# Output-projection weight staging for the last token block, deferred sums of squares for blocks 2 and 3, and an earlier start on the second MLP weight group

A Trainium2 kernel in Tile, reviewed for correctness before it was run.

## The reference

~~~python
import jax, jax.numpy as jnp
from jax import lax
import numpy as np
D_MODEL = 1024
BATCH = 1
SEQ = 2048
DEPTH = 1
PLE_DIM = 256
MIX_WIDTH = D_MODEL
GDN_WIDTH = MIX_WIDTH // 2
HGRN_WIDTH = MIX_WIDTH - GDN_WIDTH
HEAD_DIM = 128
GDN_HEADS = GDN_WIDTH // HEAD_DIM
HGRN_HEADS = HGRN_WIDTH // HEAD_DIM
CONV_WIDTH = 4
GDN_CHUNK = 64
HGRN_CHUNK = 16
D_FF = 4 * D_MODEL
EPS = 1e-6
OFF_GDN_QKV = 0
OFF_GDN_Z = OFF_GDN_QKV + 3 * GDN_WIDTH
OFF_GDN_A = OFF_GDN_Z + GDN_WIDTH
OFF_GDN_B = OFF_GDN_A + GDN_HEADS
OFF_HG_F = OFF_GDN_B + GDN_HEADS
OFF_HG_I = OFF_HG_F + HGRN_WIDTH
OFF_HG_Q = OFF_HG_I + HGRN_WIDTH
OFF_HG_G = OFF_HG_Q + HGRN_WIDTH
IN_COLS = OFF_HG_G + HGRN_WIDTH
kernel_name = 'hymba_gdn_hgrn2_sandwich_ple'
def rms_norm(x, w):
    xf = x.astype(jnp.float32)
    xf = xf * lax.rsqrt(jnp.mean(xf * xf, axis=-1, keepdims=True) + EPS)
    return (xf * w.astype(jnp.float32)).astype(x.dtype)
def gated_head_norm(o, w, z):
    o = o * lax.rsqrt(jnp.mean(o * o, axis=-1, keepdims=True) + EPS)
    return o * w.astype(jnp.float32) * jax.nn.silu(z)
def l2norm(t):
    return t * lax.rsqrt(jnp.sum(t * t, axis=-1, keepdims=True) + EPS)
def causal_depthwise_conv(x, w):
    k_w = w.shape[0]
    xp = jnp.pad(x, ((0, 0), (k_w - 1, 0), (0, 0)))
    return lax.conv_general_dilated(xp, w[:, None, :], window_strides=(1,), padding='VALID',
                                    dimension_numbers=('NWC', 'WIO', 'NWC'),
                                    feature_group_count=x.shape[-1])
def gated_delta_rule_chunked(q, k, v, g, beta):
    bsz, t_len, nh, dk = q.shape
    dv = v.shape[-1]
    c = GDN_CHUNK
    n = t_len // c
    q = q * (dk ** -0.5)
    q, k, v = (t.transpose(0, 2, 1, 3).reshape(bsz, nh, n, c, t.shape[-1]) for t in (q, k, v))
    g, beta = (t.transpose(0, 2, 1).reshape(bsz, nh, n, c) for t in (g, beta))
    gc = jnp.cumsum(g, axis=-1)
    causal = jnp.tril(jnp.ones((c, c), bool))
    strict = jnp.tril(jnp.ones((c, c), bool), -1)
    decay = jnp.exp(jnp.where(causal, gc[..., :, None] - gc[..., None, :], -jnp.inf))
    k_beta = k * beta[..., None]
    v_beta = v * beta[..., None]
    lmat = jnp.einsum('bhncd,bhnsd->bhncs', k_beta, k) * decay
    a_mat = jnp.eye(c, dtype=jnp.float32) + jnp.where(strict, lmat, 0.0)
    solve = lambda rhs: lax.linalg.triangular_solve(a_mat, rhs, left_side=True, lower=True,
                                                    unit_diagonal=True)
    u = solve(v_beta)
    w = solve(k_beta * jnp.exp(gc)[..., None])
    qk = jnp.einsum('bhncd,bhnsd->bhncs', q, k) * decay
    qg = q * jnp.exp(gc)[..., None]
    k_tail = k * jnp.exp(gc[..., -1:] - gc)[..., None]
    chunk_decay = jnp.exp(gc[..., -1])
    xs = tuple(jnp.moveaxis(t, 2, 0) for t in (u, w, qk, qg, k_tail, chunk_decay))
    def step(s, inp):
        u_n, w_n, qk_n, qg_n, kt_n, cd_n = inp
        v_new = u_n - jnp.einsum('bhcd,bhde->bhce', w_n, s)
        o = jnp.einsum('bhcd,bhde->bhce', qg_n, s) + jnp.einsum('bhcs,bhse->bhce', qk_n, v_new)
        s = s * cd_n[..., None, None] + jnp.einsum('bhcd,bhce->bhde', kt_n, v_new)
        return s, o
    s0 = jnp.zeros((bsz, nh, dk, dv), jnp.float32)
    _, o = lax.scan(step, s0, xs)
    return o.transpose(1, 0, 3, 2, 4).reshape(bsz, t_len, nh, dv)
def hgrn2_chunked(q, k, v, log_f):
    bsz, t_len, nh, dk = q.shape
    dv = v.shape[-1]
    c = HGRN_CHUNK
    n = t_len // c
    to_chunks = lambda t: jnp.moveaxis(t.reshape(bsz, n, c, nh, t.shape[-1]), 1, 0)
    bc = jnp.cumsum(to_chunks(log_f), axis=2)
    causal = jnp.tril(jnp.ones((c, c), bool))[None, :, :, None, None]
    def step(s, inp):
        q_n, k_n, v_n, b_n = inp
        pair = jnp.exp(jnp.where(causal, b_n[:, :, None] - b_n[:, None, :], -jnp.inf))
        att = jnp.einsum('bihd,bjhd,bijhd->bhij', q_n, k_n, pair)
        o = jnp.einsum('bhij,bjhe->bihe', att, v_n) + jnp.einsum('bihd,bhde->bihe', q_n * jnp.exp(b_n), s)
        b_last = b_n[:, -1]
        s = s * jnp.exp(b_last)[..., None] + jnp.einsum('bjhd,bjhe->bhde',
                                                         k_n * jnp.exp(b_last[:, None] - b_n), v_n)
        return s, o
    s0 = jnp.zeros((bsz, nh, dk, dv), jnp.float32)
    _, o = lax.scan(step, s0, (to_chunks(q), to_chunks(k), to_chunks(v), bc))
    return jnp.moveaxis(o, 0, 1).reshape(bsz, t_len, nh, dv)
def setup_inputs(seed: int = 0) -> dict:
    key = jax.random.key(seed)
    ks = jax.random.split(key, 20)
    f32 = jnp.float32
    nrm = lambda k, shape, scale: scale * jax.random.normal(k, shape, f32)
    gain = lambda k, shape: 1.0 + 0.02 * jax.random.normal(k, shape, f32)
    return {
        'x': jax.random.normal(ks[0], (BATCH, SEQ, D_MODEL), f32),
        'p': jax.random.normal(ks[1], (DEPTH, BATCH, SEQ, PLE_DIM), f32),
        'pre_mix_norm': gain(ks[2], (DEPTH, D_MODEL)),
        'w_in': nrm(ks[3], (DEPTH, D_MODEL, IN_COLS), D_MODEL ** -0.5),
        'gdn_conv': nrm(ks[4], (DEPTH, CONV_WIDTH, 3 * GDN_WIDTH), CONV_WIDTH ** -0.5),
        'gdn_a_log': jnp.log(jax.random.uniform(ks[5], (DEPTH, GDN_HEADS), f32, 1.0, 16.0)),
        'gdn_dt_bias': nrm(ks[6], (DEPTH, GDN_HEADS), 0.1),
        'gdn_norm': gain(ks[7], (DEPTH, HEAD_DIM)),
        'hgrn_lb_logits': nrm(ks[8], (DEPTH, HGRN_WIDTH), 1.0),
        'hgrn_norm': gain(ks[9], (DEPTH, HEAD_DIM)),
        'w_out': nrm(ks[10], (DEPTH, MIX_WIDTH, D_MODEL), MIX_WIDTH ** -0.5),
        'post_mix_norm': gain(ks[11], (DEPTH, D_MODEL)),
        'pre_mlp_norm': gain(ks[12], (DEPTH, D_MODEL)),
        'w_mlp_up': nrm(ks[13], (DEPTH, D_MODEL, D_FF), D_MODEL ** -0.5),
        'w_mlp_down': nrm(ks[14], (DEPTH, D_FF, D_MODEL), D_FF ** -0.5),
        'post_mlp_norm': gain(ks[15], (DEPTH, D_MODEL)),
        'w_ple_proj': nrm(ks[16], (DEPTH, PLE_DIM, D_MODEL), PLE_DIM ** -0.5),
        'ple_norm': gain(ks[17], (DEPTH, D_MODEL)),
        'w_ple_gate': nrm(ks[18], (DEPTH, D_MODEL, D_MODEL), D_MODEL ** -0.5),
    }
def reference(x, p, pre_mix_norm, w_in, gdn_conv, gdn_a_log, gdn_dt_bias, gdn_norm,
              hgrn_lb_logits, hgrn_norm, w_out, post_mix_norm, pre_mlp_norm, w_mlp_up,
              w_mlp_down, post_mlp_norm, w_ple_proj, ple_norm, w_ple_gate):
    f32 = jnp.float32
    bsz, t_len, _ = x.shape
    lb_cum = jnp.cumsum(jax.nn.softmax(hgrn_lb_logits.astype(f32), axis=0), axis=0)
    lower_bounds = lb_cum - lb_cum[0:1]
    h = x
    for i in range(DEPTH):
        hn = rms_norm(h, pre_mix_norm[i])
        proj = jnp.einsum('btd,dc->btc', hn, w_in[i]).astype(f32)
        qkv = proj[..., OFF_GDN_QKV:OFF_GDN_Z]
        z_gdn = proj[..., OFF_GDN_Z:OFF_GDN_A].reshape(bsz, t_len, GDN_HEADS, HEAD_DIM)
        a_gdn = proj[..., OFF_GDN_A:OFF_GDN_B]
        b_gdn = proj[..., OFF_GDN_B:OFF_HG_F]
        f_pre = proj[..., OFF_HG_F:OFF_HG_I].reshape(bsz, t_len, HGRN_HEADS, HEAD_DIM)
        i_hg = proj[..., OFF_HG_I:OFF_HG_Q].reshape(bsz, t_len, HGRN_HEADS, HEAD_DIM)
        q_hg = proj[..., OFF_HG_Q:OFF_HG_G].reshape(bsz, t_len, HGRN_HEADS, HEAD_DIM)
        g_hg = proj[..., OFF_HG_G:IN_COLS].reshape(bsz, t_len, HGRN_HEADS, HEAD_DIM)
        qkv = jax.nn.silu(causal_depthwise_conv(qkv, gdn_conv[i].astype(f32)))
        q_a, k_a, v_a = jnp.split(qkv, 3, axis=-1)
        q_a = l2norm(q_a.reshape(bsz, t_len, GDN_HEADS, HEAD_DIM))
        k_a = l2norm(k_a.reshape(bsz, t_len, GDN_HEADS, HEAD_DIM))
        v_a = v_a.reshape(bsz, t_len, GDN_HEADS, HEAD_DIM)
        beta = jax.nn.sigmoid(b_gdn)
        g_dec = -jnp.exp(gdn_a_log[i].astype(f32)) * jax.nn.softplus(a_gdn + gdn_dt_bias[i].astype(f32))
        o_a = gated_delta_rule_chunked(q_a, k_a, v_a, g_dec, beta)
        o_a = gated_head_norm(o_a, gdn_norm[i], z_gdn)
        lb = lower_bounds[i].reshape(HGRN_HEADS, HEAD_DIM)
        log_f = jnp.logaddexp(jax.nn.log_sigmoid(f_pre), jnp.log(lb) + jax.nn.log_sigmoid(-f_pre))
        k_b = (1.0 - lb) * jax.nn.sigmoid(-f_pre)
        o_b = hgrn2_chunked(jax.nn.silu(q_hg), k_b, i_hg, log_f)
        o_b = gated_head_norm(o_b, hgrn_norm[i], g_hg)
        mix = jnp.concatenate([o_a.reshape(bsz, t_len, GDN_WIDTH),
                               o_b.reshape(bsz, t_len, HGRN_WIDTH)], axis=-1).astype(h.dtype)
        mix_out = jnp.einsum('btc,cd->btd', mix, w_out[i])
        h = h + rms_norm(mix_out, post_mix_norm[i])
        u = jnp.einsum('btd,df->btf', rms_norm(h, pre_mlp_norm[i]), w_mlp_up[i])
        y = jnp.einsum('btf,fd->btd', jnp.square(jax.nn.relu(u)), w_mlp_down[i])
        h = h + rms_norm(y, post_mlp_norm[i])
        e = rms_norm(jnp.einsum('bte,ed->btd', p[i], w_ple_proj[i]), ple_norm[i])
        gate = jax.nn.sigmoid(jnp.einsum('btd,de->bte', h, w_ple_gate[i]))
        h = h + e * gate
    return h
_drawn_inputs = setup_inputs
def setup_inputs(seed=0):
    import zlib
    import numpy as np
    out = dict(_drawn_inputs(seed))
    spreads = {}
    factors = {'gdn_a_log': 4.188,
     'gdn_dt_bias': 8.0,
     'gdn_norm': 21.2,
     'hgrn_norm': 15.867,
     'post_mix_norm': 10.544,
     'pre_mlp_norm': 14.339,
     'post_mlp_norm': 18.501,
     'ple_norm': 36.394}
    for name, (base, spread) in spreads.items():
        noise = np.random.default_rng([zlib.crc32(name.encode()), seed]).standard_normal(out[name].shape)
        drawn = base * np.exp(spread * noise) if base else spread * noise
        out[name] = __import__('jax').numpy.asarray(drawn.astype(out[name].dtype))
    for name, factor in factors.items():
        out[name] = (out[name] * factor).astype(out[name].dtype)
    return out
~~~

## The kernel before

This version passed the check below.

Parts that the change does not touch are left out, as marked.

~~~python
from contextlib import ExitStack
from functools import partial
import numpy as np
import concourse.bass as bass
import concourse.tile as tile
from concourse import mybir
from concourse._compat import with_exitstack
F32 = mybir.dt.float32
F32R = mybir.dt.float32r
BF16 = mybir.dt.bfloat16
U32 = mybir.dt.uint32
AF = mybir.ActivationFunctionType
ALU = mybir.AluOpType
AX = mybir.AxisListType
PSUM = bass.MemoryType.PSUM
DRAM = bass.MemoryType.DRAM
P = 128
T = 2048
D = 1024
KD = D // P
QT = 512
NQ = T // QT
NC = QT // P
FF = 4096
PLE = 256
EPS = 1e-6
LEVELS = (1, 2, 4, 8, 16, 32, 64)
SB = 32
NB = P // SB
GR = P // (NC * NB)
GC = SB // GR
R_PREMIX, R_POSTMIX, R_PREMLP, R_POSTMLP, R_PLE = 0, 8, 16, 24, 32
R_GNORM, R_HNORM, R_LB, R_CONV = 40, 41, 42, 46
N_ROWS = R_CONV + 48
C_IDENT, C_NEG, C_UNIT, C_MASK = 0, 1, 3, 4
N_CONST = C_MASK + len(LEVELS)
OUT_STEPS = (1, 5) + tuple(range(7, 15)) + (15, 25)
MLP_STEPS = (1, 5) + tuple(range(7, 25, 2))
A_STEPS = ((3, 6, 7, 8, 9, 10, 12, 14) + tuple(range(16, 24)) + (24, 26, 28, 30, 32, 34, 36)
           + tuple(o for c in range(38, 50, 3) for o in (c, c + 1.5, c + 2))
           + (50, 52, 54, 56, 57, 58, 60, 61))
I_STEPS = (22,)
B_STEPS = (24, 26, 28, 30, 32, 34, 36, 38, 40, 42, 43, 44, 45, 46, 48, 50, 52, 53, 54, 56, 57)
A_AHEAD = (-8, -6)
A_LAST = (A_STEPS[:16] + (24, 25, 27, 28, 29, 30, 31) + tuple(range(32, 44))
          + (44, 46, 48, 49, 50, 51, 53, 54))
B_LAST = tuple(range(24, 38)) + (39, 41, 42, 43, 44, 46, 47)
LAST = 44
# ... lines 49 to 64 left out
def trunk(ctx, tc, x, xT, pT, vecs, w_in, w_ab, gdn_a_log, gdn_dt_bias, w_out, w_up, w_down,
          w_ple, w_gate, consts, out):
    nc = tc.nc
    V, S, G, PE = nc.vector, nc.scalar, nc.gpsimd, nc.tensor
    c0 = ctx.enter_context(tc.tile_pool(name="c0", bufs=1))
    ra = ctx.enter_context(tc.tile_pool(name="ra", bufs=10))
    wctx = ctx.enter_context(ExitStack())
    wp = wctx.enter_context(tc.tile_pool(name="wp", bufs=3, side="right"))
    st = ctx.enter_context(tc.tile_pool(name="st", bufs=2))
    cp = ctx.enter_context(tc.tile_pool(name="cp", bufs=1))
    ones = cp.tile([P, P], F32R, name="ones")
    sm = ctx.enter_context(tc.tile_pool(name="sm", bufs=3))
    sm.tile([P, 16], F32, tag="pad", name="pad", bufs=1)
    dr = ctx.enter_context(tc.tile_pool(name="dr", bufs=1, space=DRAM))
    pm = ctx.enter_context(tc.tile_pool(name="pm", bufs=2, space=PSUM))
    pp = ctx.enter_context(tc.tile_pool(name="pp", bufs=4, space=PSUM))
    ph = pp
    po = ctx.enter_context(tc.tile_pool(name="po", bufs=2, space=PSUM))
    def bank(name, pool=None):
        return (pool or pm).tile([P, QT], F32, tag="ps", name=name)
# ... lines 85 to 87 left out
    cm = mixers.enter_context(tc.tile_pool(name="cm", bufs=1))
    cst = cm.tile([P, N_CONST, P], F32, name="cst")
    rows = cp.tile([N_ROWS, P], F32, name="rows")
    dec = c0.tile([4, 2], F32, name="dec")
# ... lines 92 to 95 left out
    cols = cp.tile([P, N_ROWS], F32, name="cols")
    ple_w = c0.tile([P, KD], F32, name="ple_w")
# ... lines 98 to 100 left out
    lb = c0.tile([P, 4], F32, name="lb")
    lb1 = c0.tile([P, 4], F32, name="lb1")
    ha = c0.tile([P, 4], F32, name="ha")
    hna = c0.tile([P, 4], F32, name="hna")
    hb = c0.tile([P, 4], F32, name="hb")
    nexpa = c0.tile([4, 1], F32, name="nexpa")
# ... lines 107 to 121 left out
    mhalf = c0.tile([P, NC], F32, name="mhalf")
    V.memset(mhalf, -0.5)
    one = cm.tile([P, P], F32, name="one")
    V.memset(one, 1.0)
    V.tensor_copy(ones, one)
    def rsqrt(v):
        G.tensor_tensor(v, v, mhalf, ALU.pow)
    def split(t, eng, raw):
        S.activation(t[:, 0], raw, AF.Copy)
        eng.tensor_tensor(t[:, 1], raw, t[:, 0], ALU.subtract)
    def weights(name, src, k=KD):
        w = wp.tile([P, 2, k, P], F32R, tag="whl", name=f"w_{name}")
        raw = wp.tile([P, k, P], F32, tag="raw", name=f"raw_{name}", bufs=2)
# ... lines 135 to 138 left out
    def keep(key, w):
        c = dr.tile([P, 2 * KD * P], F32, name=f"cache_{key}")
        nc.sync.dma_start(c, w.bitcast(F32).rearrange("p h k n -> p (h k n)"))
        cached[key] = c
    def reload(key, name):
        w = wp.tile([P, 2, KD, P], F32R, tag="whl", name=f"w_{name}")
# ... lines 145 to 155 left out
    def operand(pool, src, name, scale=None, rsb=None, raw=None, stage=None):
        if raw is None:
            raw = stage.tile([P, QT], F32, tag="ld", name=f"raw_{name}", bufs=2)
# ... lines 159 to 161 left out
        t = pool.tile([P, 2, QT], F32R, tag="ring", name=name)
# ... lines 163 to 169 left out
    def squares(acc, src, k, name, eng=V):
        if acc is None:
            acc = st.tile([P, QT], F32, tag="acc", name=f"acc_{name}", bufs=3)
            S.activation(acc, src, AF.Square)
        else:
            sq = st.tile([P, QT], F32, tag="sq", name=f"sq_{name}_{k}", bufs=1)
# ... lines 176 to 178 left out
    def spread(m, name):
        rd = dr.tile([1, QT], F32, name=f"rd_{name}")
        nc.sync.dma_start(rd.rearrange("o (p n) -> (o p) n", n=NC), m)
        return rd
    def spread_load(rd, name, pool=None, tag="rsb", bufs=2):
        rsb = (pool or st).tile([P, QT], F32, tag=tag, name=f"rsb_{name}", bufs=bufs)
# ... lines 185 to 193 left out
    mixd = [[dr.tile([P, QT], F32, name=f"mixd{q}_{k}") for k in range(KD)] for q in range(NQ)]
    h1d = [[dr.tile([P, QT], F32, name=f"h1d{q}_{k}") for k in range(KD)] for q in range(NQ)]
    h2d = [[dr.tile([P, QT], F32, name=f"h2d{q}_{k}") for k in range(KD)] for q in range(NQ)]
    ed = [[dr.tile([P, QT], F32, name=f"ed{q}_{k}") for k in range(KD)] for q in range(NQ)]
    ple_r = [None] * NQ
    def norm_steps(acc, scale, eps, name, done, pool=None):
        hl = st.tile([P, 2, QT], F32R, tag="hl", name=f"hl_{name}", bufs=1)
        split(hl, V, acc)
        yield
        ps = bank(f"nrm_{name}", pool or pp)
        PE.matmul(ps, ones, hl[:, 0, :], start=True, stop=False)
        PE.matmul(ps, ones, hl[:, 1, :], start=False, stop=True)
        row = acc[0:1, :]
        S.activation(row, ps[0:1, :], AF.Copy)
        sd = dr.tile([1, QT], F32, name=f"sd_{name}")
        nc.sync.dma_start(sd, row)
        yield
        m = sm.tile([P, NC], F32, tag="m", name=f"m_{name}")
# ... lines 212 to 216 left out
        rd = dr.tile([1, QT], F32, name=f"rd_{name}")
        nc.sync.dma_start(rd.rearrange("o (p n) -> (o p) n", n=NC), m)
        done(rd)
    def stage_ple(i, name):
        raw = wp.tile([P, KD, P], F32, tag="raw", name=f"raw_{name}", bufs=2)
        nc.sync.dma_start(raw.rearrange("p (d k) n -> p d k n", k=2),
                          w_ple[4 * i : 4 * i + 4].rearrange("d p k n -> p d k n"))
        def ready(eng):
            w = wp.tile([P, 2, KD, P], F32R, tag="whl", name=f"w_{name}")
            for half in range(2):
                sl = slice(half * KD // 2, (half + 1) * KD // 2)
                split(w[:, :, sl], eng, raw[:, sl])
            return w
        return ready
    def embed_tile(q, d, w, pt, accs, pool, bufs):
        ps = bank(f"mme_{q}_{d}")
        project(ps, w[:, :, 2 * (d % 4) : 2 * (d % 4) + 2], pt)
        e = pool.tile([P, QT], F32, tag="ld", name=f"e{q}_{d}", bufs=bufs)
        S.activation(e, ps, AF.Copy)
        accs[q] = squares(accs[q], ps, d, f"e{q}")
        return lambda: nc.sync.dma_start(ed[q][d], e)
    ctx.enter_context(tc.manual_schedule(engines={mybir.EngineType.PE}))
# ... lines 239 to 244 left out
    def mix_operands(q):
        xin[q] = []
        for k in range(KD):
            t = next_pool().tile([P, 2, QT], F32R, tag="ring", name=f"mixT{q}_{k}")
            nc.sync.dma_start(plain(t), mixd[q][k])
            split_in_place(t)
            xin[q].append(t)
            yield
    order = [(q, d) for q in range(NQ) for d in range(KD)]
    staged_out, ready, RAW = {}, {}, 3
    def stage_out(j):
        if j < len(order) and order[j][0] < RAW:
            raw = wp.tile([P, KD, P], F32, tag="raw", name=f"raw_out{j}", bufs=2)
            nc.sync.dma_start(raw, w_out[order[j][1]])
            staged_out[j] = raw
    def ready_out(j):
        if j >= len(order):
            return
        if j not in staged_out:
            ready[j] = reload(f"out{order[j][1]}", f"out{j}")
            return
        ready[j] = wp.tile([P, 2, KD, P], F32R, tag="whl", name=f"w_out{j}")
        split(ready[j], V, staged_out.pop(j))
        if order[j][0] == 0:
            keep(f"out{order[j][1]}", ready[j])
    clock, agenda = [0], {}
    def tick():
        for gen in agenda.pop(clock[0], ()):
            next(gen, None)
        clock[0] += 1
    def half():
        for gen in agenda.pop(clock[0] - 0.5, ()):
            next(gen, None)
    with ExitStack() as ectx:
        es = ectx.enter_context(tc.tile_pool(name="es", bufs=1))
        with tc.manual_schedule(engines={mybir.EngineType.SP}):
            ple0 = stage_ple(0, "plea0")
            praw = [es.tile([P, 2, QT], F32, name=f"praw{q}") for q in range(2)]
            nc.sync.dma_start(praw[0], pT[:, tok(0)].rearrange("(k p) t -> p k t", p=P))
            rows4 = x[tok(0), :].rearrange("(p c) d -> p c d", c=NC)
            xs = es.tile([P, NC, D], F32, name="xs")
# ... lines 286 to 293 left out
            xraw = es.tile([P, KD, QT], F32, name="xraw")
# ... lines 295 to 300 left out
            ss = c0.tile([P, NC], F32, tag="ss", name="ss_x0", bufs=2)
            for c in range(NC):
                S.activation(xs[:, c], xs[:, c], AF.Square, accum_out=ss[:, c : c + 1])
            V.tensor_scalar(ss, ss, 1.0 / D, EPS, ALU.mult, ALU.add)
            rsqrt(ss)
            stores = []
# ... lines 307 to 314 left out
            for d, q in [(d, 1) for d in range(4)] + [(d, q) for d in range(4, KD) for q in range(2)]:
                stores.append(embed_tile(q, d, ple[d // 4], pts[q], accs, es, 6))
                stores.pop(0)()
                if len(xts[0]) < KD:
                    k = len(xts[0])
                    xts[0].append(operand(ra, None, f"xt0_{k}", col(R_PREMIX + k), rsb, raw=xraw[:, k]))
            for f in stores:
                f()
    with mixers as mctx:
        mp = mctx.enter_context(tc.tile_pool(name="mp", bufs=1))
        m2 = mctx.enter_context(tc.tile_pool(name="m2", bufs=2))
        def flat(t):
            return t.rearrange("p a b -> p (a b)")
        def mt(name, tag, bufs=1, shape=(P, NC, P)):
            return mp.tile(list(shape), F32, tag=tag, name=name, bufs=bufs)
        hist = mp.tile([P, 12, 3], F32, name="hist")
        bound = mp.tile([P, 12, 3], F32, name="bound")
        V.memset(bound, 0.0)
        um = {lev: mp.tile([P, NC // 2, P], F32, name=f"um{lev}") for lev in (5, 6)}
        part = {lev: mp.tile([P, NC // 2, P], F32, name=f"part{lev}") for lev in (5, 6)}
        xt_full = mp.tile([P, NC, P], F32, name="xt_full")
# ... lines 336 to 338 left out
        for h in range(8):
            s0 = mp.tile([P, P], F32, tag=f"S{h}", name=f"S{h}_0", bufs=2)
            V.memset(s0, 0.0)
            state[h] = s0
        def x_scale(q):
            ss2 = sm.tile([P, 2, NC], F32, tag="ss2", name=f"ss2_x{q}")
            rows4 = x[tok(q), :].rearrange("(p c) d -> p c d", c=NC)
            halves, loaded = [(c, a) for c in range(NC) for a in range(2)], []
            for i in range(len(halves) + 1):
                if i < len(halves):
                    c, a = halves[i]
                    t = m2.tile([P, QT], F32, tag="ld", name=f"xs{q}_{c}_{a}", bufs=2)
# ... lines 351 to 357 left out
            ss = c0.tile([P, NC], F32, tag="ss", name=f"ss_x{q}", bufs=2)
# ... lines 359 to 363 left out
        def stage(name, src, k=KD):
            raw = wp.tile([P, k, P], F32, tag="raw", name=f"raw_{name}", bufs=2)
            nc.sync.dma_start(raw, src)
            def ready():
                w = wp.tile([P, 2, k, P], F32R, tag="whl", name=f"w_{name}")
# ... lines 369 to 371 left out
        def decays(ps, q):
            gb = mt(f"gb_{q}", "gb", 1, (36, QT))
            sp = m2.tile([4, QT], F32, tag="tmp", name=f"sp_{q}")
            se = m2.tile([4, QT], F32, tag="th", name=f"se_{q}")
# ... lines 376 to 386 left out
            gd = dr.tile([4, QT], F32, name=f"gd{q}")
# ... lines 388 to 397 left out
            gcol = sm.tile([P, NC, 36], F32, tag="gcol", name=f"gcol_{q}", bufs=2)
# ... lines 399 to 401 left out
        def boundary():
            w = cols[:, R_CONV : R_CONV + 36].rearrange("p (t j) -> p t j", t=3)
            V.tensor_tensor(bound, hist, w[:, 0, :, None].broadcast_to([P, 12, 3]), ALU.mult)
            for tap, n in ((1, 2), (2, 1)):
                t = sm.tile([P, 12, n], F32, tag="bt", name=f"bt{tap}", bufs=1)
                V.tensor_tensor(t, hist[:, :, tap:], w[:, tap, :, None].broadcast_to([P, 12, n]), ALU.mult)
                V.tensor_tensor(bound[:, :, :n], bound[:, :, :n], t, ALU.add)
        def conv_silu(ps, j, name, tag, bufs, back):
            acc = m2.tile([P, QT], F32, tag="tmp", name=f"acc_{name}")
# ... lines 411 to 416 left out
            y = m2.tile([P, QT], F32, tag=tag, name=f"y_{name}", bufs=bufs)
# ... lines 418 to 438 left out
        def gate(ps, name):
            zt = m2.tile([P, QT], F32, tag="zt", name=f"zt_{name}", bufs=4)
            S.activation(zt, ps, AF.Silu)
            return zt
        def finish(q, h, pso, zt, extra, eps, n):
            og = st.tile([P, QT], F32, tag="late", name=f"og_{n}")
            sq = st.tile([P, QT], F32, tag="acc", name=f"osq_{n}", bufs=3)
# ... lines 446 to 460 left out
        def gdn_mixer(q, h, live):
# ... lines 462 to 468 left out
            cd = sm.tile([P, NC], F32, tag="cd", name=f"cd_{n}")
            tail = sm.tile([P, NC], F32, tag="tail", name=f"tail_{n}")
# ... lines 471 to 481 left out
            ssk = sm.tile([P, NC], F32, tag="ssk", name=f"ssk_{n}")
            rk = sm.tile([P, NC], F32, tag="rk", name=f"rk_{n}")
            cc = sm.tile([P, NC], F32, tag="cc", name=f"cc_{n}")
            ncc = sm.tile([P, NC], F32, tag="ncc", name=f"ncc_{n}")
            inv = sm.tile([P, NC], F32, tag="inv", name=f"inv_{n}")
            psk = turned(kT, f"k{n}", pp)
            ktail = mt(f"kt_{n}", "ktail", 2)
            for c in range(NC):
                junk = m2.tile([P, P], BF16, tag="jk", name=f"jk_{n}_{c}")
# ... lines 491 to 504 left out
            q2 = m2.tile([P, QT], F32, tag="q2", name=f"q2_{n}")
# ... lines 506 to 528 left out
            ud = dr.tile([NC, NB, SB, SB], F32, name=f"ud_{n}")
# ... lines 530 to 558 left out
            xd = dr.tile([NC, NB, SB, SB], F32, name=f"xd_{n}")
# ... lines 560 to 605 left out
            for c in range(NC):
# ... lines 607 to 609 left out
                r = m2.tile([P, P], F32, tag="r", name=f"r_{n}_{c}", bufs=1)
# ... lines 611 to 614 left out
                w = m2.tile([P, P], F32, tag="w", name=f"w_{n}_{c}")
# ... lines 616 to 619 left out
                s2 = mp.tile([P, P], F32, tag=f"S{h}", name=f"S_{n}_{c}", bufs=2)
# ... lines 621 to 625 left out
            yield from finish(q, h, pso, live.pop("z"), q2, EPS * EPS * P, n)
        def side(t, n, s, late):
            h = n // 2
            return bass.AP(t.tensor, t.offset + (s if late else 0),
                           [list(t.ap[0]), [h - s if late else h + s, 2], [2 * s, h // (2 * s)], [1, s]])
        def side_of_chunks(t, s, late):
            return bass.AP(t.tensor, t.offset + (s if late else 0),
                           [list(t.ap[0]), [QT // 2 - s if late else QT // 2 + s, 2], [P, 2], [2 * s, P // (2 * s)], [1, s]])
# ... lines 634 to 638 left out
        def hgrn_mixer(q, h, live):
# ... lines 640 to 659 left out
            for lev, s in enumerate(LEVELS):
# ... lines 661 to 686 left out
                if 2 * s < P:
                    keys = m2.tile([P, QT // 2], F32, tag="keys", name=f"keys_{n}_{lev}")
# ... lines 689 to 703 left out
            for c in range(NC):
# ... lines 705 to 709 left out
                s2 = mp.tile([P, P], F32, tag=f"S{4 + h}", name=f"S_{n}_{c}", bufs=2)
# ... lines 711 to 724 left out
        def to_f(ps, q, h, g, b):
            n = f"h{q}_{h}"
            th = m2.tile([P, QT], F32, tag="th", name=f"th_{n}")
            fold(th, ps, AF.Tanh, 0.5)
            f = m2.tile([P, QT], F32, tag="f", name=f"f_{n}", bufs=1)
            qk = m2.tile([P, 2, QT], F32, tag="qk", name=f"qk_{n}")
# ... lines 731 to 733 left out
        def to_i(ps, q, h, g, b):
            iT = m2.tile([P, QT], F32, tag="tmp", name=f"iT_h{q}_{h}")
            fold(iT, ps, AF.Copy)
            b["i"] = iT
        def turn_i(q, h, b):
            n = f"h{q}_{h}"
            v = m2.tile([P, NC, P], F32, tag="v", name=f"v_{n}", bufs=2)
# ... lines 741 to 747 left out
        KINDS = ((4, to_k), (0, to_q), (8, to_v), (12, to_z), (16, to_f), (20, to_i), (24, to_hq), (28, to_hg))
        decay = {}
        works = []
        def at(t, gen, offsets):
            for o in offsets:
                agenda.setdefault(t + o, []).append(gen)
# ... lines 754 to 758 left out
        STEPS = SPT = 3
# ... lines 760 to 783 left out
        def load_x(q):
            rsb = spread_load(x_r[q], f"x{q}", m2, "rsx", 1)
            raws = {}
            def load(k):
                raws[k] = m2.tile([P, QT], F32, tag="ld", name=f"raw_xt{q}_{k}", bufs=2)
# ... lines 789 to 791 left out
            def ready(k):
                t = ra.tile([P, 2, QT], F32R, tag="ring", name=f"xt{q}_{k}")
# ... lines 794 to 799 left out
            for k in (2, 4):
                t = wp.tile([P, 2, QT], F32, tag="raw", name=f"raw_xt{q}_{k}", bufs=2)
# ... lines 802 to 816 left out
        def down_sums(g):
            a = [wp.tile([P, 2, QT], F32, tag="raw", name=f"wd{g}_{i}", bufs=2) for i in range(2)]
# ... lines 819 to 828 left out
            for i, names in enumerate((("2", "3"), ("4", "1"))):
                c = dr.tile([P, 2 * QT], F32, name=f"sumd{g}_{i}")
# ... lines 831 to 912 left out
    second.append(ctx.enter_context(tc.tile_pool(name="rb", bufs=18, reuse_waits="tile")))
    f2 = ctx.enter_context(tc.tile_pool(name="f2", bufs=1, reuse_waits="tile"))
    octx = ctx.enter_context(ExitStack())
    tp = octx.enter_context(tc.tile_pool(name="tp", bufs=2, reuse_waits="tile"))
    beat = [0]
    def later(gen, offsets):
        for o in offsets:
            agenda.setdefault(clock[0] + o, []).append(gen)
# ... lines 921 to 934 left out
    def ytile(name):
        return f2.tile([P, QT], F32, tag="y", name=name, bufs=16)
    def late(src, name):
        t = st.tile([P, QT], F32, tag="late", name=name)
# ... lines 939 to 941 left out
    def rstd_steps(acc, scale, eps, name, done, pool=None, home=None, wait=False):
        hl = st.tile([P, 2, QT], F32R, tag="hl", name=f"hl_{name}", bufs=1)
        split(hl, V, acc)
        yield
        ps = bank(f"nrm_{name}", pool or pp)
        PE.matmul(ps, ones, hl[:, 0, :], start=True, stop=False)
        PE.matmul(ps, ones, hl[:, 1, :], start=False, stop=True)
        r = home() if home else st.tile([P, QT], F32, tag="rsb", name=f"r_{name}", bufs=2)
        t = st.tile([P, QT], F32, tag="sq", name=f"rr_{name}", bufs=1)
# ... lines 951 to 956 left out
        V.tensor_tensor(r, r, t, ALU.mult)
        if wait:
            yield
        done(r)
    def row_of(rows, q):
        def store(r):
            rows[q] = dr.tile([1, QT], F32, name=f"row{len(kept_rows)}")
# ... lines 964 to 967 left out
    def residual(q, y_of, rsb, skip, gain, dst, name, sums=None):
        xk = late(skip(0), f"x{name}{q}_0")
        y = y_of(0)
        total, put = None, None
        for d in range(KD):
            yield
            if put:
                nc.sync.dma_start(*put)
            if d + 1 < KD:
                nxt, ynxt = late(skip(d + 1), f"x{name}{q}_{d + 1}"), y_of(d + 1)
            V.scalar_tensor_tensor(y, y, col(gain + d), rsb, ALU.mult, ALU.mult)
            V.tensor_tensor(y, y, xk, ALU.add)
            put = dst[d], y
            if sums is not None:
                total = squares(total, y, d, f"{sums}{q}")
            xk, y = nxt, ynxt
        yield
        nc.sync.dma_start(*put)
        return total
    def normed(q, ys, acc, skip, gain, dst, name, sums=None, pool=None):
        rd = []
        yield from rstd_steps(acc, 1.0 / D, EPS, f"{name}{q}", rd.append, pool)
        total = yield from residual(q, lambda d: ys[d], rd[0], skip, gain, dst, name, sums)
        if sums is not None:
            yield from rstd_steps(total, 1.0 / D, EPS, f"{sums}{q}", partial(h1_r.__setitem__, q), pool,
                                  lambda: tp.tile([P, QT], F32, tag="rsn", name=f"rn{q}"))
    o_r = {}
    def passed(q):
        rsb = spread_load(o_r[q], f"po{q}")
        def y_of(d):
            y = ytile(f"yp{q}_{d}")
            nc.sync.dma_start(y, yod[q][d])
            return y
        total = yield from residual(q, y_of, rsb, lambda d: xT[blk(d), tok(q)], R_POSTMIX, h1d[q], "p", "h")
        yield from rstd_steps(total, 1.0 / D, EPS, f"h{q}", row_of(h1_r, q), po, wait=True)
    yod = {q: [dr.tile([P, QT], F32, name=f"yod{q}_{d}") for d in range(KD)] for q in (2, 3)}
    def run(gen):
        for _ in gen:
            pass
    tops = {}
    def moving(half, n, k, raw):
        x = next_pool().tile([P, 2, QT], F32R, tag="ring", name=f"t{n}_{half}_{k}")
        split(x, V, raw)
        tops[half][n].append(x)
    def start_operands(half):
        tops[half] = {n: [] for n in ("11", "3", "1", "2", "21", "4", "22")}
    first_b = {}
    def early_operands():
        start_operands(0)
        for k in range(KD // 2):
            for n, kk in (("11", k), ("21", k + KD // 2)):
                b = first_b[kk] = ytile(f"be_{kk}")
                nc.sync.dma_start(b, h1d[0][kk])
                V.scalar_tensor_tensor(b, b, col(R_PREMLP + kk), h1_r[0], ALU.mult, ALU.mult)
                moving(0, n, k, b)
                yield
    def up_operands(half, rsb):
        qs = (2 * half, 2 * half + 1)
        early = half in tops
        if not early:
            start_operands(half)
        for k in range(KD // 2):
            n = f"{half}_{k}"
            b11, b21, b12, b22, t3, t2, t4 = (once(lambda i=i: ytile(f"b{i}_{n}")) for i in range(7))
            if early:
                b11, b21 = (lambda k=k: first_b[k]), (lambda k=k: first_b[k + KD // 2])
            for b, s, kk in ((b12, 1, k), (b22, 1, k + KD // 2), (b11, 0, k), (b21, 0, k + KD // 2)):
                if early and s == 0:
                    continue
                nc.sync.dma_start(b(), h1d[qs[s]][kk])
                V.scalar_tensor_tensor(b(), b(), col(R_PREMLP + kk), rsb[s], ALU.mult, ALU.mult)
            yield
            if not early:
                moving(half, "11", k, b11())
            V.tensor_tensor(t3(), b22(), b12(), ALU.subtract)
            V.tensor_tensor(b12(), b12(), b11(), ALU.subtract)
            yield
            moving(half, "3", k, t3())
            moving(half, "1", k, b12())
            yield
            V.tensor_tensor(t2(), b22(), b12(), ALU.subtract)
            moving(half, "2", k, t2())
            if not early:
                moving(half, "21", k, b21())
            yield
            V.tensor_tensor(t4(), b21(), t2(), ALU.subtract)
            moving(half, "4", k, t4())
            moving(half, "22", k, b22())
            yield
    def once(make):
        kept = []
        def get():
            if not kept:
                kept.append(make())
            return kept[0]
        return get
    prep, x = None, {}
    def u_block(n, t, raw):
        x[n] = t
        split(t.rearrange("p h k n -> p h (k n)"), V, raw)
    def two_blocks(*them):
        w = wp.tile([P, 2, KD, P], F32R, tag="whl", name=f"w_u{them[0][0]}")
# ... lines 1070 to 1074 left out
    for j, (q, d) in enumerate(order):
        if d == 0:
            ys, acc = [], None
            if q < 2:
                later(mix_operands(q + 1), range(2, 18, 2))
            if q == 1:
                later(mix_operands(3), range(17, 25))
        ready_out(j + 2)
        stage_out(j + 3)
        if j == len(order) - 5:
            u_raw = [wp.tile([P, 2, QT], F32, tag="raw", name=f"u_raw{i}", bufs=2) for i in range(2)]
            a1, a2 = w_up[0], w_up[FF // P // 2]
            for t, i, src in ((u_raw[0], 0, a1[:, : KD // 2]), (u_raw[1], 1, a1[:, KD // 2 :]),
                              (u_raw[0], 1, a2[:, : KD // 2]), (u_raw[1], 0, a2[:, KD // 2 :])):
                nc.sync.dma_start(t[:, i].rearrange("p (k n) -> p k n", n=P), src)
        if j == len(order) - 2:
            two_blocks(("11", u_raw[0][:, 0]), ("12", u_raw[1][:, 1]))
        if j == len(order) - 1:
            (a11, a21), (s1, s4) = ((t[:, 0], t[:, 1]) for t in u_raw)
            b22 = two_blocks(("22", s1), None)
            V.tensor_tensor(s1, s1, a21, ALU.add)
            V.tensor_tensor(a21, a11, a21, ALU.subtract)
            u_block("3", b22, a21)
        if (q, d) == (2, 1):
            early = early_operands()
            later(early, range(KD))
        if prep is None and h1_r[1] is not None:
            run(early)
            prep = up_operands(0, h1_r)
            later(prep, range(0, 24, 1))
        if j in held:
            ps = held.pop(j)
        else:
            ps = bank(f"mmo_{q}_{d}", pp)
            product(ps, columns(ready.pop(j)), xin[q])
        y = ytile(f"yo{q}_{d}") if q < 2 else tp.tile([P, QT], F32, tag="stg", name=f"yo{q}_{d}")
        S.activation(y, ps, AF.Copy)
        acc = squares(acc, ps, d, f"o{q}")
        ys.append(y)
        if q >= 2:
            nc.sync.dma_start(yod[q][d], y)
        if d == KD - 1 and q < 2:
            later(normed(q, ys, acc, lambda d, q=q: xT[blk(d), tok(q)], R_POSTMIX, h1d[q], "o", "h"), OUT_STEPS)
        elif d == KD - 1:
            later(rstd_steps(acc, 1.0 / D, EPS, f"o{q}", row_of(o_r, q), po, wait=True), OUT_STEPS[:2] + (9,))
    b2 = two_blocks(("1", s1), None)
    V.tensor_tensor(a11, s1, a11, ALU.subtract)
    u_block("2", b2, a11)
    V.tensor_tensor(s4, s4, a11, ALU.subtract)
    u_block("4", wp.tile([P, 2, KD // 2, P], F32R, tag="raw", name="w_u4", bufs=2), s4)
    run(prep)
# ... lines 1126 to 1128 left out
    def block(name):
        return bp[0].tile([P, 2, KD // 2, P], F32R, tag="blk", name=name)
    NG = FF // P // 2
    def up_weights(half, g, x):
        n = f"{half}_{g}"
        kh = KD // 2
        a1, a2 = w_up[g], w_up[g + NG]
        a = {}
        for k, src in (("11", a1[:, :kh]), ("21", a2[:, :kh]), ("22", a2[:, kh:]), ("12", a1[:, kh:])):
            a[k] = ytile(f"a{k}_{n}")
            nc.sync.dma_start(a[k].rearrange("p (k n) -> p k n", n=P), src)
        yield
        def to(k, raw):
            x[k] = block(f"wu{k}_{n}")
            split(x[k].rearrange("p h k n -> p h (k n)"), V, raw)
        to("11", a["11"])
        s1 = ytile(f"s1_{n}")
        V.tensor_tensor(s1, a["21"], a["22"], ALU.add)
        V.tensor_tensor(a["21"], a["11"], a["21"], ALU.subtract)
        yield
        to("12", a["12"])
        s2 = ytile(f"s2_{n}")
        V.tensor_tensor(s2, s1, a["11"], ALU.subtract)
        yield
        to("2", s2)
        yield
        to("3", a["21"])
        yield
        to("22", a["22"])
        s4 = ytile(f"s4_{n}")
        V.tensor_tensor(s4, a["12"], s2, ALU.subtract)
        yield
        to("1", s1)
        to("4", s4)
    STRASSEN_DOWN = True
    hidd = {}
    def keep_hidden(half, g, n, t):
        hidd[half, n, g] = dr.tile([P, QT], F32, name=f"hid{n}_{half}_{g}")
# ... lines 1167 to 1169 left out
    def hidden(half, g, c):
        n = f"{half}_{g}"
        keep_hidden(half, g, "22", c["22"])
        if not STRASSEN_DOWN:
            yield
            keep_hidden(half, g, "12", c["12"])
            return
        t1, t2, t4 = (ytile(f"ht{k}_{n}") for k in (1, 2, 4))
        V.tensor_tensor(t1, c["12"], c["11"], ALU.subtract)
        V.tensor_tensor(c["12"], c["22"], c["12"], ALU.subtract)
        V.tensor_tensor(t2, c["22"], t1, ALU.subtract)
        V.tensor_tensor(t4, c["21"], t2, ALU.subtract)
        yield
        for k, t in (("1", t1), ("3", c["12"]), ("2", t2), ("4", t4)):
            keep_hidden(half, g, k, t)
    stored = []
    def up(half, g, x, between, together=False):
        n = f"{half}_{g}"
        t = tops[half]
        c = {}
        def add(new, old, ps):
            if old != new:
                c[new] = ytile(f"u{new}_{n}")
            V.tensor_tensor(c[new], c[old], ps, ALU.add)
        pools = (pp, pp, pm, po, pp, pp, pm, po)
        seven = (("11", "11"), ("12", "21"), ("2", "2"), ("3", "3"), ("22", "4"), ("1", "1"), ("4", "22"))
        for i, (w, m) in enumerate(seven):
            for gen in between.get(i, ()):
                next(gen, None)
            if i == 2 and stored:
                next(stored.pop(0), None)
            if i in (3, 6):
                k = "11" if i == 3 else "21"
                keep_hidden(half, g, k, c[k])
            if together and i == 2:
                rest = seven[2:]
                sums = [bank(f"u{w}_{n}", pool) for (w, m), pool in zip(rest, pools[2:])]
                for k in range(KD // 2):
                    for ps, (w, m) in zip(sums, rest):
# ... lines 1209 to 1237 left out
    if STRASSEN_DOWN:
        DOWN = (("11", "11"), ("12", "21"), ("2", "2"), ("3", "3"), ("22", "4"), ("1", "1"), ("4", "22"))
    else:
        DOWN = (("11", "11"), ("12", "21"), ("21", "11"), ("22", "21"), ("11", "12"), ("12", "22"), ("21", "12"),
                ("22", "22"))
    ND = len(DOWN) * NG
    LOOK = 3
    ring = {}
    def down_pair(half, j):
# ... lines 1247 to 1250 left out
        a = bp[0].tile([P, 2, QT], F32R, tag="blk", name=f"da_{half}_{j}")
# ... lines 1252 to 1258 left out
        b = bp[0].tile([P, 2, QT], F32R, tag="blk", name=f"db_{half}_{j}")
# ... lines 1260 to 1267 left out
    def down(half, between):
# ... lines 1269 to 1287 left out
        for i, (wn, hn) in enumerate(DOWN):
# ... lines 1289 to 1293 left out
            for g in range(NG):
# ... lines 1295 to 1297 left out
                for gen in between.get(ND - j, ()):
                    next(gen, None)
                down_pair(half, j + LOOK)
                a, b = ring.pop((half, j))
                for d in range(4):
                    mm(ps[d], a[:, 0, blk(d)], b[:, 0, :], first and g == 0, False)
                    mm(ps[d], a[:, 0, blk(d)], b[:, 1, :], False, False)
                    mm(ps[d], a[:, 1, blk(d)], b[:, 0, :], False, final and g == NG - 1)
            if STRASSEN_DOWN:
                if i == 0:
                    copies(ps, "u")
                elif i == 1:
                    sums(ps, "11", "u")
                    close(0, y["11"])
                elif i == 2:
                    sums(ps, "u", "u")
                elif i == 3:
                    sums(ps, "22", "u")
                elif i == 4:
                    sums(ps, "21", "22")
                    close(0, y["21"])
                    end(0, pp)
                elif i == 5:
                    sums(ps, "22", "22")
                    sums(ps, "u", "u")
                    close(1, y["22"])
                else:
# ... lines 1325 to 1327 left out
                    end(1, None)
            elif final:
                n = wn[0] + hn[1]
                copies(ps, n)
                close(int(hn[1]) - 1, y[n])
                if wn[0] == "2":
                    end(int(hn[1]) - 1, (po, None)[int(hn[1]) - 1])
    def gate_operands(q):
        xin[q] = []
        for k in range(KD):
            t = next_pool().tile([P, 2, QT], F32R, tag="ring", name=f"h2T{q}_{k}")
# ... lines 1339 to 1343 left out
    def gate_weights(half, d):
# ... lines 1345 to 1349 left out
        for k in range(2):
            raw = ytile(f"rg_{half}_{d}_{k}")
            nc.sync.dma_start(raw.rearrange("p (k n) -> p k n", n=P), w_gate[d][:, k * KD // 2 : (k + 1) * KD // 2])
            t = block(f"wg_{half}_{d}_{k}")
            split(t.rearrange("p h k n -> p h (k n)"), V, raw)
            gated[half, d].append(t)
    def first_gates():
        for d in range(2):
            gate_weights(0, d)
            yield
    nxt = {}
    gen = up_weights(0, 1, nxt)
    next(gen)
    up(0, 0, x, {}, True)
    wctx.close()
    bp.append(ctx.enter_context(tc.tile_pool(name="bp", bufs=10, side="right", reuse_waits="tile")))
    run(gen)
    x = nxt
    for half in range(2):
        for g in range(NG):
            if half == 0 and g == 0:
                continue
            between = {}
            if g + 1 < NG:
                nxt = {}
                gen = up_weights(half, g + 1, nxt)
                between = {i: [gen] for i in range(7)}
            else:
                pairs = down_pairs(half)
                between = {i: [pairs] for i in (2, 4, 6)}
            if half == 0 and g == 1:
                later(passed(2), list(range(2, 38, 4)) + [40, 46, 50])
            if half == 0 and g == 6:
                later(passed(3), list(range(2, 38, 4)) + [40, 46, 50])
            up(half, g, x, between)
            x = nxt
        if half == 0:
            x, nxt = {}, {}
            gen = up_weights(1, 0, x)
            between = {i: [gen] for i in range(1, 8)}
            ops = up_operands(1, [spread_load(h1_r[q], f"n{q}") for q in (2, 3)])
            for i in range(ND - 4, ND - 67, -3):
                between.setdefault(i, []).append(ops)
        else:
            gen = first_gates()
            between = {i: [gen] for i in (3, 1)}
            ops = [gate_operands(0), gate_operands(1)]
            for n, o in enumerate(ops):
# ... lines 1398 to 1400 left out
        for v in between.values():
            for gen in v:
                run(gen)
        assert not stored
    def embedded(q, d, rsb):
        t = bp[0].tile([P, 2, QT], F32, tag="blk", name=f"eg{q}_{d}")
# ... lines 1407 to 1411 left out
    for half in range(2):
        qs = (2 * half, 2 * half + 1)
        if half == 0:
            later(gate_operands(2), range(8, 24, 2))
            later(gate_operands(3), range(32, 48, 2))
        for d in range(KD):
            w = gated.pop((half, d))
            for a in puts:
                nc.sync.dma_start(*a)
            puts = []
            if d + 1 == KD and half == 0:
                rsb = {q: spread_load(ple_r[q], f"pg{q}", None, "acc", 3) for q in (2, 3)}
            for s, q in enumerate(qs):
# ... lines 1425 to 1431 left out
                if nq < NQ:
                    es[nq, nd] = embedded(nq, nd, rsb[nq])
                t = es.pop((q, d))
                for at, ps in banks:
                    e, th = t[:, 0, at], t[:, 1, at]
# ... lines 1437 to 1451 left out
def kernel(x, p, pre_mix_norm, w_in, gdn_conv, gdn_a_log, gdn_dt_bias, gdn_norm, hgrn_lb_logits,
# ... lines 1453 to 1473 left out
    for name, v in given:
        v = np.ascontiguousarray(v)
        arrays[f"in_{name}_dram"] = v
        args.append(nc.dram_tensor(f"in_{name}_dram", v.shape, mybir.dt.from_np(v.dtype),
                                   kind="ExternalInput").ap())
    args.append(nc.dram_tensor("out_0_dram", (D, T), F32, kind="ExternalOutput").ap())
# ... lines 1480 to 1484 left out
~~~

## The change

The last quarter of the output projection stops reloading a cached high/low weight pair. It loads the raw weight again, rounds the high part on the scalar engine and fetches only the saved low part from DRAM, which halves the cache traffic. For token blocks 2 and 3 the sums of squares move out of the projection loop into a `summed` generator that reads the stored outputs back during the MLP up phase, with `passed` shifted later to match. The early MLP operands start later, and the Strassen sums of the second up-weight group are formed while the first group runs.

~~~diff
--- before.py
+++ after.py
@@ -250,24 +250,27 @@
             split_in_place(t)
             xin[q].append(t)
             yield
     order = [(q, d) for q in range(NQ) for d in range(KD)]
-    staged_out, ready, RAW = {}, {}, 3
+    staged_out, ready, rests, RAW = {}, {}, {}, 3
     def stage_out(j):
-        if j < len(order) and order[j][0] < RAW:
+        if j < len(order):
             raw = wp.tile([P, KD, P], F32, tag="raw", name=f"raw_out{j}", bufs=2)
             nc.sync.dma_start(raw, w_out[order[j][1]])
             staged_out[j] = raw
     def ready_out(j):
         if j >= len(order):
             return
-        if j not in staged_out:
-            ready[j] = reload(f"out{order[j][1]}", f"out{j}")
-            return
-        ready[j] = wp.tile([P, 2, KD, P], F32R, tag="whl", name=f"w_out{j}")
-        split(ready[j], V, staged_out.pop(j))
+        w = ready[j] = wp.tile([P, 2, KD, P], F32R, tag="whl", name=f"w_out{j}")
+        raw, d = staged_out.pop(j), order[j][1]
+        if order[j][0] < RAW:
+            split(w, V, raw)
+        else:
+            nc.sync.dma_start(w[:, 1].bitcast(F32), rests[d])
+            S.activation(w[:, 0], raw, AF.Copy)
         if order[j][0] == 0:
-            keep(f"out{order[j][1]}", ready[j])
+            rests[d] = dr.tile([P, KD, P], F32, name=f"rest{d}")
+            nc.sync.dma_start(rests[d], w[:, 1].bitcast(F32))
     clock, agenda = [0], {}
     def tick():
         for gen in agenda.pop(clock[0], ()):
             next(gen, None)
@@ -999,8 +1002,17 @@
             nc.sync.dma_start(y, yod[q][d])
             return y
         total = yield from residual(q, y_of, rsb, lambda d: xT[blk(d), tok(q)], R_POSTMIX, h1d[q], "p", "h")
         yield from rstd_steps(total, 1.0 / D, EPS, f"h{q}", row_of(h1_r, q), po, wait=True)
+    def summed(q):
+        total, y = None, late(yod[q][0], f"ys{q}_0")
+        for d in range(KD):
+            yield
+            nxt = late(yod[q][d + 1], f"ys{q}_{d + 1}") if d + 1 < KD else None
+            total = squares(total, y, d, f"o{q}")
+            y = nxt
+        yield
+        yield from rstd_steps(total, 1.0 / D, EPS, f"o{q}", row_of(o_r, q), po, wait=True)
     yod = {q: [dr.tile([P, QT], F32, name=f"yod{q}_{d}") for d in range(KD)] for q in (2, 3)}
     def run(gen):
         for _ in gen:
             pass
@@ -1096,9 +1108,9 @@
             V.tensor_tensor(a21, a11, a21, ALU.subtract)
             u_block("3", b22, a21)
         if (q, d) == (2, 1):
             early = early_operands()
-            later(early, range(KD))
+            later(early, range(11, 11 + KD))
         if prep is None and h1_r[1] is not None:
             run(early)
             prep = up_operands(0, h1_r)
             later(prep, range(0, 24, 1))
@@ -1108,16 +1120,15 @@
             ps = bank(f"mmo_{q}_{d}", pp)
             product(ps, columns(ready.pop(j)), xin[q])
         y = ytile(f"yo{q}_{d}") if q < 2 else tp.tile([P, QT], F32, tag="stg", name=f"yo{q}_{d}")
         S.activation(y, ps, AF.Copy)
-        acc = squares(acc, ps, d, f"o{q}")
+        if q < 2:
+            acc = squares(acc, ps, d, f"o{q}")
+        else:
+            nc.sync.dma_start(yod[q][d], y)
         ys.append(y)
-        if q >= 2:
-            nc.sync.dma_start(yod[q][d], y)
         if d == KD - 1 and q < 2:
             later(normed(q, ys, acc, lambda d, q=q: xT[blk(d), tok(q)], R_POSTMIX, h1d[q], "o", "h"), OUT_STEPS)
-        elif d == KD - 1:
-            later(rstd_steps(acc, 1.0 / D, EPS, f"o{q}", row_of(o_r, q), po, wait=True), OUT_STEPS[:2] + (9,))
     b2 = two_blocks(("1", s1), None)
     V.tensor_tensor(a11, s1, a11, ALU.subtract)
     u_block("2", b2, a11)
     V.tensor_tensor(s4, s4, a11, ALU.subtract)
@@ -1128,9 +1139,9 @@
     bp = []
     def block(name):
         return bp[0].tile([P, 2, KD // 2, P], F32R, tag="blk", name=name)
     NG = FF // P // 2
-    def up_weights(half, g, x):
+    def up_weights(half, g, x, ahead=False):
         n = f"{half}_{g}"
         kh = KD // 2
         a1, a2 = w_up[g], w_up[g + NG]
         a = {}
@@ -1140,8 +1151,19 @@
         yield
         def to(k, raw):
             x[k] = block(f"wu{k}_{n}")
             split(x[k].rearrange("p h k n -> p h (k n)"), V, raw)
+        if ahead:
+            s1, s2, s4 = (ytile(f"s{i}_{n}") for i in (1, 2, 4))
+            V.tensor_tensor(s1, a["21"], a["22"], ALU.add)
+            V.tensor_tensor(a["21"], a["11"], a["21"], ALU.subtract)
+            V.tensor_tensor(s2, s1, a["11"], ALU.subtract)
+            V.tensor_tensor(s4, a["12"], s2, ALU.subtract)
+            yield
+            for k, t in (("11", a["11"]), ("12", a["12"]), ("2", s2), ("3", a["21"]), ("22", a["22"]), ("1", s1),
+                         ("4", s4)):
+                to(k, t)
+            return
         to("11", a["11"])
         s1 = ytile(f"s1_{n}")
         V.tensor_tensor(s1, a["21"], a["22"], ALU.add)
         V.tensor_tensor(a["21"], a["11"], a["21"], ALU.subtract)
@@ -1357,11 +1379,11 @@
         for d in range(2):
             gate_weights(0, d)
             yield
     nxt = {}
-    gen = up_weights(0, 1, nxt)
+    gen = up_weights(0, 1, nxt, True)
     next(gen)
-    up(0, 0, x, {}, True)
+    up(0, 0, x, {2: [gen]}, True)
     wctx.close()
     bp.append(ctx.enter_context(tc.tile_pool(name="bp", bufs=10, side="right", reuse_waits="tile")))
     run(gen)
     x = nxt
@@ -1376,12 +1398,12 @@
                 between = {i: [gen] for i in range(7)}
             else:
                 pairs = down_pairs(half)
                 between = {i: [pairs] for i in (2, 4, 6)}
-            if half == 0 and g == 1:
-                later(passed(2), list(range(2, 38, 4)) + [40, 46, 50])
-            if half == 0 and g == 6:
-                later(passed(3), list(range(2, 38, 4)) + [40, 46, 50])
+            if half == 0 and g in (2, 6):
+                later(summed((g + 2) // 4 + 1), list(range(2, 20, 2)) + [20, 24, 28])
+            if half == 0 and g in (5, 9):
+                later(passed((g + 3) // 4), list(range(2, 38, 4)) + [40, 46, 50])
             up(half, g, x, between)
             x = nxt
         if half == 0:
             x, nxt = {}, {}
~~~

## The check

The check is the build for the chip, then a run in the instruction-level simulator with its race detector on. The run must end, and the outputs must be finite and agree with the reference within bounds. The ways it can end:

A. it passes
B. a data race: two accesses to the same memory (SBUF, PSUM or DRAM) that nothing orders, a PSUM bank conflict among them
C. a semaphore race: a wait that different increments can meet, or an increment or clear that is not ordered with a wait and can change what the wait sees
D. deadlock or hang: instructions wait on each other for ever, whether the build finds the cycle, the simulator stops, or the run times out
E. NaN or inf turns up in an output or on the way
F. wrong values: finite, but they differ from the reference by more than the check allows
G. a read of memory that was never written or still holds another tile's data, or an access out of bounds
H. the build refuses the kernel: no space, an operand or instruction that the hardware rules do not allow, or a check of the builder such as low-precision accumulation
I. the chip stops the program with an error

## The review, before the run

**Slots of tag `raw` at the end of the projection loop (least trusted).** The tag has `bufs=2`. Previously `stage_out` stopped at `order[j][0] < RAW`, so the last staged tile was `raw_out23`. From then on the two slots were free for `u_raw`. Now `if j < len(order)` stages all 32, and the unchanged lines around it need checking with numbers.

- j=27 runs `ready_out(29)` and `stage_out(30)`. Then `if j == len(order) - 5` creates and loads `u_raw0` and `u_raw1`.
- j=28 runs `ready_out(30)` and `stage_out(31)`, so `raw_out31` is first written after both `u_raw` tiles.
- j=29 runs `ready_out(31)`, which reads it in `S.activation(w[:, 0], raw, AF.Copy)`.

First writes within a tag keep code order. `u_raw0` takes the slot of `raw_out29`, and `u_raw1` takes that of `raw_out30`. `raw_out31` therefore needs a `u_raw` tile to be released.

Both `u_raw` tiles live past the loop. `u_raw0` holds `a11`, read by `u_block("2", b2, a11)` and by `V.tensor_tensor(s4, s4, a11, ...)`. `u_raw1` holds `s1` and `s4`. Its last read is the split into `w_u4`, which is itself a later tile of tag `raw`.

**Can `u_raw0` be released without `raw_out31`?** `u_block("2", b2, a11)` writes `b2`, a `whl` tile with three slots. The `whl` order is `w_out29`, `w_out30`, `w_out31`, `w_u11` (j=30), `w_u22` (j=31), then `w_u1`, which is `b2`.

- `w_u11` takes the slot of `w_out29`, and `w_u22` takes that of `w_out30`.
- `b2` must wait for `w_out31`, `w_u11` or `w_u22`.
- `w_out31` is released by `product` 31. The other two are released by matmuls in `up(0, 0, ...)`, which follow product 31 on the manually ordered PE.
- Product 31 needs `w_out31[:, 0]`, which is rounded from `raw_out31`.

The cycle closes: `raw_out31` → slot of `u_raw0` → split into `b2` → slot of `w_out31` → product 31 → activation from `raw_out31`. Reordering other ready work cannot break it, because every edge is data, a slot or an order that is kept (first writes within a tag, and the PE). The old code had no such edge, since block 3 took its weights through `reload` straight into `whl`.

**Cached low part.** `rests[d]` is written from `w[:, 1]` at q=0 and read at q=3 with the same `[P, KD, P]` shape and an F32 view. The high part is the same rounding of the same raw values. Tile orders the DRAM write and read. Safe.

**`summed`.** It has eight yields in the loop, one after it and two in `rstd_steps(..., wait=True)`, so twelve `next` calls finish it. The offsets give 9 + 3 = 12. `(g + 2) // 4 + 1` gives 2 and 3 for g = 2 and 6; `(g + 3) // 4` gives 2 and 3 for g = 5 and 9. `o_r[q]` must exist before `passed(q)` starts. That leaves three groups for 28 ticks, so about nine ticks per group are needed; the code that calls `tick` there is not shown, but the spacing looks chosen for about fourteen.

**`yod`.** It is stored from `y` inside the loop, read by `summed` and again by `passed`. These are tracked DRAM tiles. Squares now come from the SBUF copy instead of PSUM, with the same fp32 values.

**`early_operands` moved by 11 ticks.** `run(early)` still completes it before `up_operands` needs `first_b`.

**`up_weights(..., ahead=True)`.** `s1 = a21 + a22`, `a21 = a11 - a21`, `s2 = s1 - a11` and `s4 = a12 - s2` match the old formulas. Seven `y` tiles fit in 16 slots. The block tiles are first requested in `run(gen)`, after `bp` is opened, and seven fit in ten.

**Numerics and PSUM.** Accumulation flags are unchanged, and removing the square's PSUM read only shortens a bank's life.

Chances: A 8%, B 1%, C 1%, D 83%, E 1%, F 2%, G 2%, H 2%, I 0%.

Forecast: D.

## The result

The version deadlocked.

~~~text
DeadlockException: Deadlock detected!
Tile raw_out31_13640 (needed by I-13641, InstDMACopy from kernel.py::258) is waiting for a slot of tag 'raw' of pool 'wp' (bufs=2); all of that tag's slots are held by u_raw0_13589, u_raw1_13590.
Tile t2_0_2_13707 (needed by I-13708, InstActivation from kernel.py::130) is waiting for a slot of tag 'ring' of pool 'rb' (bufs=18); all of that tag's slots are held by mixT3_0_12919, mixT3_1_12942, mixT3_2_12954, mixT3_3_12966, t11_0_3_13386, t1_0_0_13518, t1_0_1_13610, t1_0_2_13694, t21_0_3_13409, t22_0_0_13556, t22_0_1_13648, t2_0_0_13540, t2_0_1_13623, t3_0_0_13515, t3_0_1_13607, t3_0_2_13691, t4_0_0_13553, t4_0_1_13645.
Tile t1_0_3_13771 (needed by I-13772, InstActivation from kernel.py::130) is waiting for a slot of tag 'ring' of pool 'ra' (bufs=10); all of that tag's slots are held by mixT3_4_12989, mixT3_5_13001, mixT3_6_13013, mixT3_7_13036, t11_0_0_13280, t11_0_1_13321, t11_0_2_13358, t21_0_0_13307, t21_0_1_13335, t21_0_2_13372.
Tile w_u1_13833 (needed by I-13834, InstActivation from kernel.py::130) is waiting for a slot of tag 'whl' of pool 'wp' (bufs=3); all of that tag's slots are held by w_out31_13687, w_u11_13737, w_u22_13785.
If the tiles on a line above must be live at the same time, raise bufs= for their tag or give some of them another tag.
  line 1502, in kernel: with tile.TileContext(nc) as tc:
~~~

## The repair

A later version passed the same check. Against the failing version:

~~~diff
--- before.py
+++ after.py
@@ -245,37 +245,43 @@
     def mix_operands(q):
         xin[q] = []
         for k in range(KD):
             t = next_pool().tile([P, 2, QT], F32R, tag="ring", name=f"mixT{q}_{k}")
             nc.sync.dma_start(plain(t), mixd[q][k])
             split_in_place(t)
             xin[q].append(t)
             yield
     order = [(q, d) for q in range(NQ) for d in range(KD)]
-    staged_out, ready, rests, RAW = {}, {}, {}, 3
+    staged_out, ready, rests, RAW, RESTS = {}, {}, {}, 3, 5
     def stage_out(j):
-        if j < len(order):
+        if j < len(order) and (order[j][0] < RAW or order[j][1] < RESTS):
             raw = wp.tile([P, KD, P], F32, tag="raw", name=f"raw_out{j}", bufs=2)
             nc.sync.dma_start(raw, w_out[order[j][1]])
             staged_out[j] = raw
     def ready_out(j):
         if j >= len(order):
             return
+        q, d = order[j]
+        if j not in staged_out:
+            ready[j] = reload(f"out{d}", f"out{j}")
+            return
         w = ready[j] = wp.tile([P, 2, KD, P], F32R, tag="whl", name=f"w_out{j}")
-        raw, d = staged_out.pop(j), order[j][1]
-        if order[j][0] < RAW:
+        raw = staged_out.pop(j)
+        if q < RAW:
             split(w, V, raw)
         else:
             nc.sync.dma_start(w[:, 1].bitcast(F32), rests[d])
             S.activation(w[:, 0], raw, AF.Copy)
-        if order[j][0] == 0:
+        if q == 0 and d < RESTS:
             rests[d] = dr.tile([P, KD, P], F32, name=f"rest{d}")
             nc.sync.dma_start(rests[d], w[:, 1].bitcast(F32))
+        elif q == 0:
+            keep(f"out{d}", w)
     clock, agenda = [0], {}
     def tick():
         for gen in agenda.pop(clock[0], ()):
             next(gen, None)
         clock[0] += 1
     def half():
         for gen in agenda.pop(clock[0] - 0.5, ()):
             next(gen, None)
     with ExitStack() as ectx:
~~~

## Which parts matter

Each of these was run through the same check:

- only the part of the repair at lines 263 to 265 (from `w = ready[j] = wp.tile([P, 2, KD, P], F32R, tag="whl", name=f"w_out{j}`) of the failing version: deadlocked, as before

## Why

**The fault.** `stage_out` now stages all 32 weight tiles, because its guard became `if j < len(order):`. The old guard also required `order[j][0] < RAW`, so the last staged tile was `raw_out23`. The tail of the same loop reuses the two slots of tag `raw` for `u_raw`, and that code was not changed.

**Code order at the tail.** `len(order)` is 32. Each trip runs `ready_out(j + 2)`, then `stage_out(j + 3)`, then the `u_raw` test.

- j = 27: `stage_out(30)` writes `raw_out30`. Then `if j == len(order) - 5:` loads `u_raw0` and `u_raw1`.
- j = 28: `stage_out(31)` writes `raw_out31`.
- j = 29: `ready_out(31)` reads it in `S.activation(w[:, 0], raw, AF.Copy)`.
- j = 31: product 31 reads `w_out31`.
- After the loop: `b2 = two_blocks(("1", s1), None)`, then the last uses of `a11`, `s1` and `s4`.

The holders `u_raw0` and `u_raw1` stand before the waiter `raw_out31` in code order. Their last uses stand after it.

**The cycle.**

1. `raw_out31` needs a slot of `raw`. The first `Tile` line of the message gives both slots to `u_raw0` and `u_raw1`.
2. `u_raw0` holds `a11`, which is read last by `u_block("2", b2, a11)` and the subtraction into `s4`. `u_raw1` holds `s1` and `s4`. Both therefore need `w_u1`, the tile made by `two_blocks(("1", s1), None)`, which reads `s1` and returns `b2`.
3. `w_u1` needs a slot of `whl`. The last `Tile` line of the message gives all three to `w_out31`, `w_u11` and `w_u22`.
4. `w_out31` is freed by product 31. `w_u11` and `w_u22` are freed by the matmuls of `up(0, 0, ...)`, which stand later on the manually ordered PE.
5. Product 31 needs the high half of `w_out31`, which is rounded from `raw_out31`.

`w_out31` holds a slot although its high half is missing, because the DMA of the low part into `w[:, 1]` is its first write.

The two `ring` lines are consequences. Together the two pools still hold all eight `mixT3` tiles, which product 31, the unfinished product of block 3, reads. The other holders are `t` operands for the `up(0, 0, ...)` matmuls, which come later on the PE.

**The repair.** The deciding line is `if j < len(order) and (order[j][0] < RAW or order[j][1] < RESTS):` with `RESTS` = 5. For block 3 it stages j = 24 to 28 only. `raw_out28` is staged at j = 25 and read at j = 26, so every `raw_out` tile comes before `u_raw` and none has to wait for it. This cures the cycle by removing the edge in step 1.

The rest of the repair makes that guard usable:

- The `reload` branch in `ready_out` serves j = 29, 30 and 31. Without it `staged_out.pop(j)` would find no key.
- `elif q == 0: keep(f"out{d}", w)` fills the cache which that branch reads.
- `if q == 0 and d < RESTS` leaves d = 5 to 7 to that `elif` and avoids low-part stores that nobody reads.

The partial run agrees. The part at lines 263 to 265 alone deadlocked as before, since with everything staged `if j not in staged_out` is never true.

The changes to `summed`, `passed`, `early_operands` and `up_weights` stay in the passing version, so they are not the cause.

**Not settled.** Only `raw_out31` is staged after `u_raw`, so a guard that leaves out j = 31 alone (`RESTS` = 7) should be enough by the slot count; not run. The evidence does not say why 5 was chosen.

## On a chip

No program came out of this version, because the cycle was found when the kernel was built, so nothing reached a chip. The cycle is a real one and not an over-strict check: with two `raw` slots, three `whl` slots, and the first writes of each tag and the PE kept in code order, no order of execution satisfies it. The Trainium skill, "Debugging Trainium Hangs", lists an unsatisfiable set of dependencies or semaphore waits among the causes of hangs, so emitting the same waits would be expected to hang; not run.

## The review in hindsight

The review was right, and its chain matches the message. The deciding step was to write out the tail of the loop with numbers: `stage_out(30)` and then the `u_raw` tiles at j = 27, and `stage_out(31)` only at j = 28. It then asked whether `u_raw0` could be released without `raw_out31`, and counted the `whl` order up to `b2`. Its list of holders (`w_out31`, `w_u11`, `w_u22`) is the one on the tool's last `Tile` line.

It did not foresee the two `ring` lines, but these follow from the same stall. It left one matter on a guess: the ticks between `summed` and `passed`, where "the spacing looks chosen for about fourteen". The later version keeps those offsets and passed, so the guess did no harm, but no line shown closed it.

## What to carry to other kernels

When a loop is made to stage tiles further than before, list every other user of that tag near the loop's end, in order of first write, with trip numbers. A tile first written after long-lived holders that fill all slots of the same tag has to wait for the last use of one of them, so check whether that use depends on the waiting tile, through other tags and through an engine kept in code order as well. In a deadlock message with several tags, look for the lines that close a cycle; here the `ring` lines went away in a version that changed only the staging.
